# A change to a kernel

A Trainium2 kernel in raw Bass. Each change is traced through the code before it is run; then its result is given, and at the end why.

## The inputs

From the reference program:

~~~python
D_MODEL = 1024
BATCH = 1
SEQ = 512
DEPTH = 2
DEC_BATCH = 8
DEC_SEQ = 1
PAST_LEN = 1024
PAGE_SIZE = 128
N_EVEN = (DEPTH + 1) // 2
N_ODD = DEPTH // 2
EPS = 1e-6
BLOCK = 128
NEG = -1e30
SW_HEADS = 8
SW_KV_HEADS = 2
SW_GROUP = SW_HEADS // SW_KV_HEADS
SW_HEAD_DIM = 64
SW_WINDOW = 128
SW_ROT_DIM = SW_HEAD_DIM // 4
ROPE_THETA = 500000.0
ML_HEADS = 4
ML_QK_DIM = 64
ML_V_DIM = 128
SSD_HEADS = 16
SSD_HEAD_DIM = 64
SSD_INNER = SSD_HEADS * SSD_HEAD_DIM
SSD_GROUPS = 2
SSD_STATE = 128
SSD_CONV = 4
SSD_CONV_DIM = SSD_INNER + 2 * SSD_GROUPS * SSD_STATE
RET_HEADS = 4
RET_QK_DIM = 128
RET_V_DIM = 128
RET_ROPE_THETA = 10000.0
MEM_LEN = 256
MEM_HEADS = 4
MEM_HEAD_DIM = 128
MEM_WIDTH = MEM_HEADS * MEM_HEAD_DIM
FFN_DIM = 4 * D_MODEL
EVEN_IN = sum(EVEN_SIZES)
EVEN_OUT = SW_HEADS * SW_HEAD_DIM + ML_HEADS * ML_V_DIM
ODD_IN = sum(ODD_SIZES)
ODD_OUT = SSD_INNER + RET_HEADS * RET_V_DIM
kernel_name = 'hybrid_swa_mlstm_ssd_retention_decode_step'
~~~

The reference program's inputs, by name, type and shape:

~~~text
x_prompt: float32 [1, 512, 1024]
x_sample: float32 [8, 1, 1024]
cache_mem_k: float32 [2, 8, 256, 4, 128]
cache_mem_v: float32 [2, 8, 256, 4, 128]
cache_swa_k: float32 [1, 8, 128, 2, 64]
cache_swa_v: float32 [1, 8, 128, 2, 64]
state_mlstm_C: float32 [1, 8, 4, 64, 128]
state_mlstm_n: float32 [1, 8, 4, 64]
state_mlstm_m: float32 [1, 8, 4]
state_ssd_conv: float32 [1, 8, 3, 1536]
state_ssd: float32 [1, 8, 16, 64, 128]
state_ret: float32 [1, 8, 4, 128, 128]
mem_prompt: float32 [1, 256, 1024]
norm_mix: float32 [2, 1024]
norm_xattn: float32 [2, 1024]
norm_mem: float32 [2, 1024]
norm_ffn: float32 [2, 1024]
even_w_in: float32 [1, 1024, 2312]
mlstm_gate_bias: float32 [1, 8]
swa_q_norm: float32 [1, 64]
swa_k_norm: float32 [1, 64]
swa_sinks: float32 [1, 8]
mlstm_out_norm: float32 [1, 512]
even_w_out: float32 [1, 1024, 1024]
odd_w_in: float32 [1, 1024, 4624]
ssd_conv_w: float32 [1, 4, 1536]
ssd_conv_b: float32 [1, 1536]
ssd_dt_bias: float32 [1, 16]
ssd_a_log: float32 [1, 16]
ssd_d: float32 [1, 16]
ssd_norm: float32 [1, 1024]
ret_norm: float32 [1, 512]
odd_w_out: float32 [1, 1536, 1024]
mem_wq: float32 [2, 1024, 512]
mem_wk: float32 [2, 1024, 512]
mem_wv: float32 [2, 1024, 512]
mem_q_norm: float32 [2, 128]
mem_k_norm: float32 [2, 128]
mem_wo: float32 [2, 512, 1024]
ffn_w1: float32 [2, 1024, 4096]
ffn_w2: float32 [2, 4096, 1024]
~~~

## The kernel

This version passes the check below. Parts that the changes do not touch are left out, as marked.

~~~python
import math
from contextlib import ExitStack
import numpy as np
import concourse.bass as bass
from concourse import mybir
F32 = mybir.dt.float32
F32R = mybir.dt.float32r
ALU = mybir.AluOpType
ACT = mybir.ActivationFunctionType
AX = mybir.AxisListType
P = 128
D_MODEL, SEQ, NSAMPLE, PAST = 1024, 512, 8, 1024
TOK = SEQ + NSAMPLE
HALF = TOK // 2
DC = D_MODEL // P
NBLK = SEQ // P
# ... lines 17 to 75 left out
    def __init__(self, s):
        self.s, self.seen = s, {}
# ... lines 78 to 81 left out
    def __init__(self, nc, base, size):
        self.nc, self.base, self.size, self.at = nc, base, size, 0
# ... lines 84 to 92 left out
class Core:
# ... lines 94 to 98 left out
        base = size_of_base(nc, arena, size)
# ... lines 100 to 129 left out
        self.ps = ctx.enter_context(nc.psum_tensor("banks", [P, 8, 512], F32))
# ... lines 131 to 148 left out
        self.tiles = []
    def counter(self, name):
        self.n_semaphores += 1
        return Signal(self.ctx.enter_context(self.nc.semaphore(name)))
    def c(self, name, rows=P):
        a, n = COMMON[name]
        return self.const[0:rows, a:a + n]
# ... lines 156 to 160 left out
    def pair(self, j, rows, cols, rhs):
        return [(cols, self.const[0:rows, 2 * j + t:2 * j + t + 1].to_broadcast([rows, 64]), rhs, 64 * t)
                for t in range(2)]
# ... lines 164 to 167 left out
    def onehot(self, h, rows):
        return self.const[0:rows, h:h + 1].to_broadcast([rows, P])
# ... lines 170 to 191 left out
    base = -(-(nc.sbuf_base - size) // 32) * 32
# ... lines 193 to 196 left out
    def __init__(self, k):
        self.k = k
# ... lines 199 to 201 left out
class NextNorm:
    def __init__(self, k, gain, dst, last_read=None):
        self.k, self.gain, self.dst, self.last_read = k, gain, dst, last_read
        self.nth = k.n_norms
        k.n_norms += 1
        self.first, self.adds = self.nth * DC, self.nth * (DC - 1)
    def act(self, act, c):
        k, x = self.k, self.k.x[:, c, :]
        act.activation(self.dst[0][:, c, :], x, ACT.Copy, scale=k.col(self.gain + c)).then_inc(k.norm_high.s, 1)
# ... lines 211 to 233 left out
        for b, (c0, c1) in enumerate(HALVES):
            last = pe.matmul(k.ps[:, 6 + b, 0:HALF], k.c("ones"), k.norm_acc[:, c0:c1], start=True, stop=True)
        last.then_inc(k.square_summed.s, 1)
    def act_rstd(self, act):
# ... lines 238 to 241 left out
        act.activation(k.rstd[:, :], k.rstd[:, :], ACT.Exp, scale=-0.5).then_inc(k.rstd_done.s, 1)
    def rstd_here(self, eng):
        eng.wait_ge(self.k.rstd_done.s, self.nth + 1)
class Gemm(Stage):
    def __init__(self, k, tiles, norm=None):
        super().__init__(k)
        self.norm = norm
        self.base = len(k.tiles)
        self.mine = tiles
        k.tiles += tiles
    def pe(self, pe):
        k, ps = self.k, self.k.ps
        for i, t in enumerate(self.mine):
# ... lines 255 to 268 left out
            for kk in range(nk):
# ... lines 270 to 275 left out
                row = t["k0"] + kk - (t["other_rhs_from"] if kk >= t.get("other_rhs_from", nk) else 0)
# ... lines 277 to 286 left out
        k, ps = self.k, self.k.ps
# ... lines 288 to 323 left out
    pair_of, last_in_pair, last = [], [], {}
# ... lines 325 to 327 left out
        last[pair_of[n]] = n
    return pair_of, last_in_pair
def split_high(k, act, n):
    t = k.tiles[n]
    act.wait_ge(k.w_here[n % RING].s, 16 * k.arrivals[n])
    act.activation(k.w_hi[n % RING][:, 0:t["nk"], 0:t["m"]], k.w_raw[n % RING][:, 0:t["nk"], 0:t["m"]],
                   ACT.Copy).then_inc(k.w_hi_ready.s, 1)
# ... lines 335 to 343 left out
def stream_weights(k, sp, load):
    for n, t in enumerate(k.tiles):
# ... lines 346 to 349 left out
        for (p0, p1), (k0, k1), (c0, c1), src in t["parts"]:
            sp.dma_start(k.w_raw[n % RING][p0:p1, k0:k1, c0:c1], src).then_inc(k.w_here[n % RING].s, 16)
# ... lines 352 to 380 left out
def inside(tiles, i, kk, step):
    tiles[i].setdefault(("pe_at", kk), []).append(step)
def follow(tiles, i, dve=None, act=None, pe=None):
    for key, step in (("dve_after", dve), ("act_after", act), ("pe_before", pe)):
        if step:
            tiles[i].setdefault(key, []).append(step)
class HeadNorm(Stage):
    def __init__(self, k, name, units, mask, features, apply, width=TOK, region=None):
        super().__init__(k)
        self.units, self.mask, self.features, self.apply, self.width = units, mask, features, apply, width
        region = region or k.small
        self.sq = [region(f"{name}_sq{i}", [P, width]) for i in range(2)]
        self.rstd = [region(f"{name}_rstd{i}", [P, width]) for i in range(2)]
        s = k.norm_signals
        self.sq_ready, self.summed, self.rstd_ready, self.rstd_used = s
        self.halves = HALVES if width == TOK else [(0, width)]
        self.first, self.first_unit = k.norm_count
        k.norm_count = (self.first + sum(len(c) for c in units), self.first_unit + len(units))
# ... lines 399 to 415 left out
        for src in self.units[u]:
# ... lines 417 to 421 left out
    def act(self, act):
# ... lines 423 to 426 left out
        for u, chunks in enumerate(self.units):
# ... lines 428 to 435 left out
            act.activation(rstd, rstd, ACT.Exp, scale=-0.5).then_inc(self.rstd_ready.s, 1)
# ... lines 437 to 484 left out
        k, ps = self.k, self.k.ps
# ... lines 486 to 503 left out
        k, ps = self.k, self.k.ps
# ... lines 505 to 519 left out
        for out, src in self.loads:
            sp.dma_start(out, src).then_inc(self.late_here.s, 16)
    def act(self, act):
        for out, src in self.first:
# ... lines 524 to 530 left out
class Rope:
    def __init__(self, k, chunks, table, t):
        self.k, self.chunks, self.table, self.t = k, chunks, table, t
        self.rot, self.free, self.done = k.rope_signals
        self.base = k.n_ropes
        k.n_ropes += len(chunks)
    def pe_rotate(self, pe, i, sig, count):
        pe.wait_ge(sig.s, count)
        if i:
            pe.wait_ge(self.free.s, self.base + i)
        for b, (c0, c1) in enumerate(HALVES):
# ... lines 542 to 544 left out
    def dve_apply(self, dve, i):
        k, x, t = self.k, self.chunks[i], self.t[i % 2][:, :]
        dve.wait_ge(self.rot.s, self.base + i + 1)
        dve.tensor_tensor(two(t), k.ps[:, 6:8, 0:HALF], two(k.lc(self.table, "sin")), ALU.mult)\
           .then_inc(self.free.s, 1)
        k.dve_link(dve.tensor_tensor(x, x, k.lc(self.table, "cos"), ALU.mult))
        dve.tensor_tensor(x, x, t, ALU.add).then_inc(self.done.s, 1)
class Turn(Stage):
    def __init__(self, k, name, items, bank=4, ring=4):
        super().__init__(k)
        self.items, self.bank, self.ring = items, bank, ring
        self.done, self.free = k.turn_signals
        self.base = k.turn_count
        k.turn_count += len(items)
    def pe_item(self, pe, i):
        k, pieces = self.k, self.items[i][0]
        if i >= self.ring:
            pe.wait_ge(self.free.s, self.base + i - self.ring + 1)
        for src, c0 in pieces:
# ... lines 564 to 572 left out
    def ready(self, eng, i):
        eng.wait_ge(self.done.s, self.base + i + 1)
        if i:
            eng.wait_ge(self.free.s, self.base + i)
        return self.items[i][1](self.k.ps[:, self.bank + i % self.ring, :]), self.items[i][2]
    def dve_item(self, dve, i):
        src, dst = self.ready(dve, i)
        dve.tensor_copy(dst, src).then_inc(self.free.s, 1)
    def act_item(self, act, i):
        src, dst = self.ready(act, i)
        act.activation(dst, src, ACT.Copy).then_inc(self.free.s, 1)
# ... lines 584 to 600 left out
        tiles = []
# ... lines 602 to 619 left out
        k, ps = self.k, self.k.ps
# ... lines 621 to 662 left out
class Spread(Stage):
    def __init__(self, k, name, items):
        super().__init__(k)
        self.items = items
        self.full, self.free = k.spread_signals
        self.base = k.spread_count
        k.spread_count += len(items)
    def pe(self, pe):
        for i, (products, _) in enumerate(self.items):
            if i >= 8:
                pe.wait_ge(self.free.s, self.base + i - 7)
# ... lines 674 to 676 left out
    def dve(self, dve):
        for i, (_, take) in enumerate(self.items):
            dve.wait_ge(self.full.s, self.base + i + 1)
            take(dve, self.k.ps[:, i % 8, :]).then_inc(self.free.s, 1)
class Beside:
    def __init__(self, k, which, items, banks):
        self.k, self.items, self.banks = k, items, banks
        self.full, self.free = k.beside_signals[which]
        self.base = k.n_beside[which]
        k.n_beside[which] += len(items)
    def pe(self, pe, i):
        if i >= len(self.banks):
            pe.wait_ge(self.free.s, self.base + i - len(self.banks) + 1)
        bank = self.k.ps[:, self.banks[i % len(self.banks)], :]
        for (c0, c1), lhsT, rhs, row in self.items[i][0]:
            last = pe.matmul(bank[row:row + lhsT.shape[1], c0:c1], lhsT, rhs, start=True, stop=True)
        last.then_inc(self.full.s, 1)
    def take(self, eng, i):
        eng.wait_ge(self.full.s, self.base + i + 1)
        self.items[i][1](eng, self.k.ps[:, self.banks[i % len(self.banks)], :]).then_inc(self.free.s, 1)
def blocks(ap):
    return ap.rearrange("p (n t) -> p n t", t=P)
# ... lines 699 to 706 left out
class QueryKeyNorm:
# ... lines 708 to 734 left out
        for b, (c0, c1) in enumerate(HALVES):
# ... lines 736 to 739 left out
    def act_rstd(self, act, c):
# ... lines 741 to 745 left out
        act.activation(self.rstd[:, :], self.rstd[:, :], ACT.Exp, scale=-0.5).then_inc(self.rstd_ready.s, 1)
# ... lines 747 to 753 left out
    tiles = []
# ... lines 755 to 764 left out
    follow(tiles, 2, pe=k.load.vectors_copied)
# ... lines 766 to 786 left out
def even_turns(k, tiles, swa):
# ... lines 788 to 796 left out
    def store(act, n):
        act.wait_ge(pairs.free.s, pairs.base + 3)
# ... lines 799 to 817 left out
    def first(pe):
        pe.wait_ge(swa.masked.s, 2 * NBLK)
# ... lines 820 to 825 left out
        follow(tiles, t, lambda dve, n, i=i: memory.dve_item(dve, i))
    for i, t in ((1, 15), (3, 16), (5, 17)):
        follow(tiles, t, None, lambda act, n, i=i: memory.act_item(act, i))
class SwaPrompt:
# ... lines 830 to 858 left out
    def pe_scores(self, pe, u):
        k, ps, p, n, kb = self.k, self.k.ps, self.k.proj, u // 2, self.keys(u)
        if u:
            pe.wait_ge(self.masked.s, u)
# ... lines 863 to 871 left out
        k, ps = self.k, self.k.ps
# ... lines 873 to 886 left out
        k, ps, kb = self.k, self.k.ps, self.keys(u)
# ... lines 888 to 895 left out
    def dve_max(self, dve, u):
        k, ps, i = self.k, self.k.ps, u % 2
# ... lines 898 to 903 left out
        dve.tensor_tensor(self.s[i][:, :, :], ps[:, 4:6, :].rearrange("p v (g s) -> p (v g) s", g=2), mask, ALU.add)\
           .then_inc(self.masked.s, 1)
        dve.wait_ge(self.masked.s, u + 1)
# ... lines 907 to 919 left out
        k, ps, c, cols = self.k, self.k.ps, 2 * (u % 2), slice(u // 2 * P, u // 2 * P + P)
# ... lines 921 to 923 left out
    def act_exps(self, act, u):
# ... lines 925 to 929 left out
        act.activation(self.es[i][:, :], self.d[i][:, :], ACT.Exp).then_inc(self.exps.s, 1)
    def act_turned(self, act, u):
        k, ps = self.k, self.k.ps
# ... lines 933 to 938 left out
class SwaSample(Stage):
# ... lines 940 to 966 left out
    def act(self, act):
        k, ps = self.k, self.k.ps
# ... lines 969 to 978 left out
        act.activation(self.es[:, :], self.d[:, :], ACT.Exp).then_inc(self.exps.s, 1)
        for i in range(6):
            self.scales.take(act, i)
    def pe(self, pe):
        k, ps = self.k, self.k.ps
# ... lines 984 to 997 left out
        pe.wait_ge(self.weights.free.s, self.weights.base + 4)
# ... lines 999 to 1010 left out
    def dve(self, dve):
        k, ps, p = self.k, self.k.ps, self.k.proj
# ... lines 1013 to 1017 left out
        spread = lambda t: t[:, :].rearrange("p (b h) -> p b h", b=8)
# ... lines 1019 to 1048 left out
class Log1pExp:
    def __init__(self, k, x, e, u, l, w):
        self.k, self.x, self.e, self.u, self.l, self.w = k, x, e, u, l, w
        self.input, self.exp, self.one_plus, self.log = k.log_signals
        k.n_logs += 1
        self.nth = k.n_logs
    def dve_input(self, dve):
        dve.scalar_tensor_tensor(self.e, self.x, -1.0, self.x, ALU.mult, ALU.min).then_inc(self.input.s, 1)
    def act_exp(self, act):
        act.wait_ge(self.input.s, self.nth)
        act.activation(self.e, self.e, ACT.Exp).then_inc(self.exp.s, 1)
# ... lines 1060 to 1077 left out
    def __init__(self, k):
        self.k = k
        even_small(k)
        k.big.reset(20 * TOK * 4)
        (k.g_i, k.g_f, self.x, self.e, self.u, self.l, self.w, k.g_cum) = (
            k.big(f"gate_{n}", [4, TOK]) for n in ("i_", "f_", "x", "e", "u", "l", "w", "cum"))
        self.log1p = Log1pExp(k, self.x[:, :], self.e[:, :], self.u[:, :], self.l[:, :], self.w[:, :])
        self.here, self.exponents = (k.counter(f"gates_{n}") for n in ("m0_here", "exponents"))
# ... lines 1086 to 1151 left out
class MlstmPrompt(Stage):
    def __init__(self, k):
        super().__init__(k)
        k.small.reset(k.even_kept2)
        k.ml_state = k.small("ml_state", [P, 2, P + 1])
        k.ml_kept = k.small.at
        self.a = [k.small(f"ml_a{i}", [P, 4, P]) for i in range(2)]
        self.kw = [k.small(f"ml_kw{i}", [P, 4, 64]) for i in range(2)]
        self.den = k.small("ml_den", [P, 4, P])
        self.weights, self.st, self.a_ready, self.num, self.state, self.read = (
            k.counter(f"ml_{n}") for n in ("weights", "scores", "weighted", "num", "state", "num_read"))
    def act(self, act):
# ... lines 1164 to 1172 left out
        act.wait_ge(self.state.s, NBLK)
# ... lines 1174 to 1186 left out
    def pe(self, pe):
        k, ps, p = self.k, self.k.ps, self.k.proj
        self.pe_scores(pe, 0)
        for n in range(NBLK):
# ... lines 1191 to 1194 left out
            if n:
                pe.wait_ge(self.state.s, n)
# ... lines 1197 to 1216 left out
        k, ps, c = self.k, self.k.ps, slice(n * P, n * P + P)
# ... lines 1218 to 1224 left out
    def dve(self, dve):
        k, ps, p = self.k, self.k.ps, self.k.proj
# ... lines 1227 to 1231 left out
        for n in range(NBLK):
# ... lines 1233 to 1243 left out
            ins.then_inc(self.state.s, 1)
# ... lines 1245 to 1256 left out
            dve.wait_ge(self.state.s, n + 1)
            dve.wait_ge(self.read.s, n + 1)
class MlstmSample(Stage):
    def __init__(self, k):
        super().__init__(k)
        k.small.reset(k.ml_kept)
        self.c, self.ntok, self.here = k.ml_c, k.ml_n, k.ml_here
        memory_place(k, 0, 20480)
        self.mtok = k.mtok
        k.small.reset(k.ml_kept)
        self.t = k.small("mls_t", [P, 2, 2, P])
        self.nout = k.small("mls_n_out", [8, 2 * P])
        self.n, self.kw, self.prod = (k.small(f"mls_{n}", [P, 2, 8]) for n in ("n", "kw", "prod"))
        self.qz = k.small("mls_q", [P, 8, 2, 2])
        self.den = k.small("mls_den", [P, 2, 2, 8])
        (self.nturn, self.prep, self.vb, self.c_new, self.num) = (
            k.counter(f"mls_{n}") for n in ("n_turned", "prepared", "v_spread", "c_new", "num"))
        self.n_out, self.n_back = k.counter("mls_n_out"), k.counter("mls_n_back")
# ... lines 1275 to 1283 left out
        k, ps = self.k, self.k.ps
# ... lines 1285 to 1306 left out
        k, ps, p = self.k, self.k.ps, self.k.proj
# ... lines 1308 to 1369 left out
    tiles = []
# ... lines 1371 to 1386 left out
class MemLoad(Stage):
    def __init__(self, k, m, layer):
        super().__init__(k)
        k.small.reset()
        self.mtok = k.mtok
        if layer == 0:
            self.sq = [k.small(f"mem_sq{i}", [P, MEM]) for i in range(2)]
        k.big.reset(k.cross_kept)
        m.hm_hi, m.hm_lo = (k.big(f"hm_{n}{layer}", [P, DC, MEM], F32R) for n in ("hi", "lo"))
        self.layer, self.m = layer, m
        self.turned, self.free, self.squared, self.summed = k.mem_signals
# ... lines 1398 to 1411 left out
    def pe(self, pe):
# ... lines 1413 to 1418 left out
        for c in range(DC):
            if c >= 4:
                pe.wait_ge(self.free.s, DC * l + c - 3)
# ... lines 1422 to 1428 left out
    def dve(self, dve):
        k, m, l = self.k, self.m, self.layer
        for c in range(DC):
# ... lines 1432 to 1437 left out
            dve.scalar_tensor_tensor(m.hm_lo[:, c, :], src, g, m.hm_hi[:, c, :].bitcast(F32), ALU.mult,
                                     ALU.subtract).then_inc(self.free.s, 1)
def key_turn(k, tiles, i, m, layer, keys):
# ... lines 1441 to 1443 left out
    def store(act, n):
        act.wait_ge(turn.free.s, turn.base + 2)
# ... lines 1446 to 1451 left out
class Cross(Stage):
    def __init__(self, k, m, layer):
        super().__init__(k)
        k.small.reset()
        self.s = [k.small(f"xa_s{layer}{i}", [P, 4, MEM]) for i in range(2)]
        self.pt = k.small(f"xa_pt{layer}", [P, 4, 2, P])
        self.mx, self.nm, self.den, self.r = (
            [k.small(f"xa_{n}{layer}{i}", [P, 4]) for i in range(2)] for n in ("mx", "nm", "den", "r"))
        self.qz = k.small(f"xs_q{layer}", [P, 4, 256])
        self.pz = k.small(f"xs_p{layer}", [P, 2, 4, 256])
        self.ss, self.o = k.small(f"xs_s{layer}", [P, MEM]), k.small(f"xs_o{layer}", [P, P])
        self.smx, self.snm, self.sden, self.sr = (k.small(f"xs_{n}{layer}", [P, 1]) for n in ("mx", "nm", "den", "r"))
        (self.scores, self.max_ready, self.exps, self.probs, self.turned, self.pt_ready, self.pv, self.out) = k.xa_signals
        (self.ring, self.ring_act, self.ring_dve, self.q_ready, self.s_scores, self.s_max, self.s_exps, self.s_probs,
         self.s_turned, self.s_pt, self.s_pv, self.s_o, self.s_oturn) = k.xs_signals
        self.n0, self.l, self.m = layer * NBLK, layer, m
# ... lines 1468 to 1478 left out
        k, m, ps = self.k, self.m, self.k.ps
# ... lines 1480 to 1486 left out
        k, ps = self.k, self.k.ps
# ... lines 1488 to 1496 left out
        m, ps = self.m, self.k.ps
# ... lines 1498 to 1512 left out
        k, m, ps, b, a = self.k, self.m, self.k.ps, i // 2, i % 2
# ... lines 1514 to 1523 left out
        k, m, ps = self.k, self.m, self.k.ps
# ... lines 1525 to 1531 left out
        ps, l = self.k.ps, self.l
# ... lines 1533 to 1541 left out
        k, ps = self.k, self.k.ps
# ... lines 1543 to 1547 left out
        k, m, ps = self.k, self.m, self.k.ps
# ... lines 1549 to 1557 left out
        k, ps = self.k, self.k.ps
# ... lines 1559 to 1580 left out
        k, ps = self.k, self.k.ps
        dve.wait_ge(self.scores.s, self.n0 + n + 1)
        src = ps[:, 0:2, :].rearrange("p a (b m) -> p (a b) m", b=2)
# ... lines 1584 to 1592 left out
    def dve_out(self, dve, n):
        k, ps = self.k, self.k.ps
        dve.wait_ge(self.pv.s, self.n0 + n + 1)
        cols = slice(n * P, n * P + P)
        split_out(k, dve, k.xa_hi[:, 0:4, cols], k.xa_lo[:, 0:4, cols], blocks(ps[:, 4, :])).then_inc(self.out.s, 1)
# ... lines 1598 to 1609 left out
        k, ps = self.k, self.k.ps
# ... lines 1611 to 1619 left out
        ps = self.k.ps
# ... lines 1621 to 1629 left out
        k, ps = self.k, self.k.ps
# ... lines 1631 to 1655 left out
        ps = self.k.ps
# ... lines 1657 to 1665 left out
        ps = self.k.ps
# ... lines 1667 to 1675 left out
    def act(self, act):
        k, m, ps, l = self.k, self.m, self.k.ps, self.l
        self.ring_copied(act, 16)
        act.activation(m.v_tok[:, 0, :], ps[:, 5, :], ACT.Copy).then_inc(self.ring_act.s, 1)
# ... lines 1680 to 1694 left out
class CrossNorm:
    def __init__(self, k, tiles, first, chunks, buffers, normed=None):
        self.k, self.chunks, self.base = k, chunks, k.n_row_norms
        self.tile0, self.normed = len(k.tiles) + first, normed
        k.n_row_norms += len(chunks)
        self.sq, self.rstd = buffers[0], buffers[1:]
        self.squared, self.summed, self.rstd_ready, self.normed_out = k.row_norm_signals
        for j in range(len(chunks)):
            i = first + j
            if j:
                follow(tiles, i, None, lambda act, n, j=j: self.act_rstd(act, j - 1))
            follow(tiles, i, None, lambda act, n, j=j: self.act_square(act, j))
            follow(tiles, i + 2, pe=lambda pe, j=j: self.pe_sum(pe, j))
            follow(tiles, i + 2, lambda dve, n, j=j: self.dve_norm(dve, j))
        follow(tiles, first + len(chunks), None, lambda act, n: self.act_rstd(act, len(chunks) - 1))
# ... lines 1710 to 1724 left out
        for b, (c0, c1) in enumerate(HALVES if width == TOK else [(0, width)]):
            last = pe.matmul(k.ps[:, 6 + b, 0:c1 - c0], k.c("ones"), self.sq[:, c0:c1], start=True, stop=True)
        last.then_inc(self.summed.s, 1)
    def act_rstd(self, act, j):
# ... lines 1729 to 1732 left out
        rstd, src = self.rstd[j % 2][:, 0:width], self.banks(width)
        k.act_link(act.activation(rstd.rearrange("p (a b) -> p a b", b=src.shape[2]), src, ACT.Ln, scale=1.0 / P,
                                  bias=k.c("eps")))
        act.activation(rstd, rstd, ACT.Exp, scale=-0.5).then_inc(self.rstd_ready.s, 1)
# ... lines 1737 to 1751 left out
    tiles = memory_tiles("mem_wk", m.k_t) + out_tiles
# ... lines 1753 to 1768 left out
        inside(tiles, t, kk, lambda pe, i=i: cross.pe_keys(pe, i))
# ... lines 1770 to 1786 left out
def odd_projection(k, normed):
    w, xn = k.A["odd_w_in"][0], k.xn
    tiles = [gemm_tile(w, [(20 * P, 16)], xn, out_copy(k, k.proj[0:16, O_DT, :]), normed=normed)]
# ... lines 1790 to 1795 left out
    gates, conv = OddGates(k), Conv(k, history)
# ... lines 1797 to 1805 left out
    follow(tiles, 3, conv.dve_history)
    for c in range(12):
        i = 4 + c
        follow(tiles, i, None, lambda act, n, c=c: conv.act_start(act, c))
        follow(tiles, i + 1, lambda dve, n, c=c: conv.dve_taps(dve, c))
        follow(tiles, i + 2, None, lambda act, n, c=c: conv.act_silu(act, c))
# ... lines 1812 to 1819 stand in the diff
        i = 1 + order.index(O_RQ + j)
        inside(tiles, i + 1, 4, lambda pe, j=j, n=len(k.tiles) + i: rope.pe_rotate(pe, j, k.tile_out, n + 1))
        follow(tiles, i, lambda dve, n, j=j: rope.dve_apply(dve, j))
    ssd.rope = rope
    for n in range(NBLK):
        if n:
            ssd.block_start(tiles, 21 + 4 * n, n)
        ssd.block(tiles, 21 + 4 * n, n)
# ... lines 1828 to 1836 left out
    def __init__(self, k, normed):
        self.normed = normed
        k.small.reset((k.small.size - 12 * (24 + 11) * 4 - 64) // 32 * 32)
        k.conv_free = k.small.at
        k.hist, k.tail = k.small("conv_hist", [P, 12, 24]), k.small("conv_tail", [P, 12, 11])
        super().__init__(k, "conv_history",
                         [([(k.conv_old[:, c * P:c * P + P], 24 * c) for c in range(12)],
                           lambda b: b[:, 0:288].rearrange("p (c r) -> p c r", c=12), k.hist[:, :, :])], 6)
# ... lines 1845 to 1848 left out
class OddTurn(Turn):
    def __init__(self, k):
        items = [([(k.tail[:, 4 * g + i, :], i * P) for i in range(4)], lambda b: b[0:11, 0:512],
                  k.conv_new[:, 512 * g:512 * g + 512]) for g in range(3)]
        items += [([(k.ssd_state[:, 2 * j:2 * j + 2, :].rearrange("p a b -> p (a b)"), (j - 4 * a) * P)
                    for j in range(4 * a, 4 * a + 4)], lambda b: blocks(b[:, 0:512]), k.ssd_out[:, 4 * a:4 * a + 4, :])
                  for a in range(2)]
        items.append(([(k.proj[:, O_B + i, SEQ:TOK], i * P) for i in range(4)], lambda b: b[0:8, 0:512], k.bc_s[:, :]))
        super().__init__(k, "odd_turn", items)
    def act(self, act):
        k = self.k
        super().act(act)
        act.wait_ge(self.free.s, self.base + len(self.items))
# ... lines 1862 to 1866 left out
class Conv:
    def __init__(self, k, history):
        self.k, self.history = k, history
        self.acc = [k.small(f"conv_acc{i}", [P, TOK]) for i in range(3)]
        self.prod = k.small("conv_prod", [P, 3, 12, 8])
        assert k.small.at <= k.conv_free
        self.started, self.acc_ready, self.silu = (k.counter(f"conv_{n}") for n in ("last_tap", "taps", "silu"))
    def act_start(self, act, c):
        k = self.k
        if c >= 3:
            act.wait_ge(self.silu.s, c - 2)
        act.activation(self.acc[c % 3][:, :], k.proj[:, O_X + c, :], ACT.Copy, scale=k.col(V_CW + 36 + c))\
           .then_inc(self.started.s, 1)
    def act_silu(self, act, c):
        k = self.k
        act.wait_ge(self.acc_ready.s, c + 1)
        act.activation(k.proj[:, O_X + c, :], self.acc[c % 3][:, :], ACT.Silu, bias=k.col(V_CB + c))\
           .then_inc(self.silu.s, 1)
    def dve_history(self, dve, n):
        k = self.k
        dve.wait_ge(self.history.free.s, self.history.base + 1)
# ... lines 1888 to 1905 left out
class OddGates:
# ... lines 1907 to 1909 left out
        k.cum = k.small("ssd_cum", [16, TOK])
        k.ecum = k.small("ssd_ecum", [16, TOK])
# ... lines 1912 to 1928 left out
        self.e_ready = k.counter("ssd_ecum_ready")
# ... lines 1930 to 1933 left out
    def act_exp(self, act, n):
        act.activation(self.a[:, :], self.k.a_log[:, :], ACT.Exp).then_inc(self.a_ready.s, 1)
# ... lines 1936 to 1951 left out
    def dve_sums(self, dve, n):
        k, x, w = self.k, self.x[:, :], self.w[:, :]
        for b in range(NBLK):
            c = slice(b * P, b * P + P)
            dve.tensor_tensor_scan(k.cum[:, c], x[:, c], w[:, c], 0.0, ALU.add, ALU.add)
# ... lines 1957 to 1963 stand in the diff
        for b in range(NBLK):
            dve.tensor_scalar(k.dg[:, b, :], k.c("ident", 16)[:, 0:16], k.ecum[:, b * P + P - 1:b * P + P], None, ALU.mult)
        pairs = k.c("ident", 16)[:, 0:16].rearrange("p (j t) -> p t j", t=2)
# ... lines 1967 to 1969 left out
        place = self.of_pair[:, :].unsqueeze(2).to_broadcast([16, 8, 8])
        for out, row in ((k.dt_placed, k.dt), (k.ec_placed, k.ecum)):
            dve.tensor_tensor(out[:, :, :], row[:, SEQ:TOK].unsqueeze(1).to_broadcast([16, 8, 8]), place, ALU.mult)
        dve.tensor_scalar(k.d_placed[:, :], self.of_pair[:, :], k.d_skip[:, :], None, ALU.mult)
def odd_spread(k, tiles, first):
    columns = lambda rows: [((16 * n, 16 * n + 16), rows[:, n * P:n * P + P], k.c("ident", 16)[:, 0:16], 0)
                            for n in range(NBLK)]
    items = [(columns(k.dt), lambda dve, b: dve.tensor_copy(k.dt_col[:, :, :],
                                                            b[:, 0:64].rearrange("p (n h) -> p n h", n=NBLK))),
             (columns(k.cum), lambda dve, b: dve.tensor_scalar(k.ncum_col[:, :, :], b[:, 0:64]
# ... lines 1980 to 1983 left out
    halves = lambda placed, n: [((0, n), k.parity[:, t:t + 1].to_broadcast([16, 64]), placed, 64 * t) for t in range(2)]
    take = lambda dst: lambda dve, b: dve.tensor_copy(dst, b[:, 0:64].rearrange("p (j b) -> p j b", j=8))
    items.append((halves(k.dt_placed[:, :, :], 64), take(k.dt_pair[:, :, :])))
    items.append((halves(k.ec_placed[:, :, :], 64), take(k.ec_s[:, :, :])))
    items.append((halves(k.d_placed[:, :], 8), lambda dve, b: dve.tensor_copy(k.d_pair[:, :], b[:, 0:8])))
    spread = Beside(k, 0, items, (4, 5))
# ... lines 1990 to 1995 stand in the diff
    k.rk_tok, k.rv_tok = k.small("rk_tok", [P, NBLK, 512]), None
    k.rv_s = k.small("rv_s", [8, 512])
# ... lines 1998 to 2002 left out
    for base, dst in ((O_RK, k.rk_tok), (O_RV, k.rv_tok)):
        for h in range(4):
            items.append(([(p[:, base + h, n * P:n * P + P], n * P) for n in range(NBLK)],
                          lambda b: blocks(b[:, 0:512]), dst[:, :, h * P:h * P + P]))
    items.append(([(p[:, O_RV + h, SEQ:TOK], h * P) for h in range(4)], lambda b: b[0:8, 0:512], k.rv_s[:, :]))
    return Turn(k, "ret_turn", items)
class RetPrompt(Stage):
# ... lines 2010 to 2024 left out
        self.scores, self.a_ready, self.o, self.state = (k.counter(f"ret_{n}") for n in ("scores", "a", "o", "state"))
    def pe_scores(self, pe, n):
        k, ps, p, c = self.k, self.k.ps, self.k.proj, slice(n * P, n * P + P)
# ... lines 2028 to 2032 left out
    def pe(self, pe):
        k, ps = self.k, self.k.ps
        self.pe_scores(pe, 0)
        for n in range(NBLK):
# ... lines 2037 to 2039 left out
            if n:
                pe.wait_ge(self.state.s, n)
# ... lines 2042 to 2050 left out
    def dve(self, dve):
        k, ps, p = self.k, self.k.ps, self.k.proj
# ... lines 2053 to 2063 left out
        for n in range(NBLK):
# ... lines 2065 to 2075 left out
            ins.then_inc(self.state.s, 1)
            dve.wait_ge(self.state.s, n + 1)
    def act(self, act):
# ... lines 2079 to 2085 left out
        act.wait_ge(self.state.s, NBLK)
# ... lines 2087 to 2089 left out
    def __init__(self, k):
        super().__init__(k)
        k.small.reset(k.ret_kept)
        self.t = [k.small(f"rets_t{i}", [P, 4, P]) for i in range(2)]
        k.mid.reset(8192)
        self.qz, self.out = k.mid("rets_q", [P, 4, 256]), k.mid("rets_out", [P, P])
        self.vb, self.r_new, self.o = (k.counter(f"rets_{n}") for n in ("v_spread", "r_new", "o"))
        self.placed, self.copied, self.turned = k.sample_signals
# ... lines 2098 to 2103 left out
        k, ps, p = self.k, self.k.ps, self.k.proj
# ... lines 2105 to 2125 left out
        k, ps, p = self.k, self.k.ps, self.k.proj
# ... lines 2127 to 2143 left out
    def __init__(self, k, name, chunks):
        super().__init__(k)
        self.chunks = chunks
        self.mean = k.counter(f"{name}_mean")
# ... lines 2148 to 2166 left out
def ret_norm(k):
# ... lines 2168 to 2173 left out
    def apply(dve, u, rstd):
        x = k.proj[:, O_RQ + u, :]
        k.dve_link(dve.scalar_tensor_tensor(x, x, k.col(V_RETN + u), rstd, ALU.mult, ALU.mult))
        k.dve_link(dve.tensor_tensor(x, x, k.proj[:, O_RG + u, :], ALU.mult))
# ... lines 2178 to 2185 stand in the diff
        self.bt = [k.small(f"ssd_bt{i}", [P, 2 * P]) for i in range(2)]
        self.xw = k.small("ssd_xw", [P, 16, 64])
        assert k.small.at <= k.conv_free
        k.small.reset(at)
        k.mid.reset(2 * DC * TOK * 4)
# ... lines 2191 to 2244 stand in the diff
        last.then_inc(self.xturn.s, 1)
    def pe_b_c(self, pe, n):
        k, ps, p, c = self.k, self.k.ps, self.k.proj, slice(n * P, n * P + P)
        pe.wait_ge(self.xdt_ready.s, n + 1)
        for g in range(2):
            pe.transpose(ps[:, 6, g * P:g * P + P], p[:, O_B + g, c], k.c("ident"))
# ... lines 2251 to 2267 stand in the diff
        last.then_inc(self.y_state.s, 1)
    def pe_y(self, pe, n):
        k, ps = self.k, self.k.ps
        pe.wait_ge(self.w_ready.s, n + 1)
        if n:
            pe.wait_ge(self.y_scaled.s, n)
        for h in range(16):
            j = h // 2
            last = pe.matmul(ps[64 * (h % 2):64 * (h % 2) + 64, 4 + j // 4, (j % 4) * P:(j % 4) * P + P],
                             self.xdt[n % 2][:, h, :], self.l[n % 2][:, h, :], start=True, stop=True)
        last.then_inc(self.y.s, 1)
# ... lines 2279 to 2286 stand in the diff
        last.then_inc(self.added.s, 1)
    def act_exps(self, act, n, quarters):
        k, l = self.k, self.l[n % 2]
        for q in quarters:
            act.wait_ge(self.masked.s, 4 * n + q + 1)
            for h in range(4 * q, 4 * q + 4):
                ins = act.activation(l[:, h, :], l[:, h, :], ACT.Exp, bias=k.ncum_col[:, n, h:h + 1])
            ins.then_inc(self.l_ready.s, 1)
    def act_b(self, act, n):
        act.wait_ge(self.b_c.s, n + 1)
# ... lines 2297 to 2314 stand in the diff
        for g in range(2):
            ins = dve.tensor_tensor(self.xdt[n % 2][:, 8 * g:8 * g + 8, :],
                                    ps[:, 6 + g, :].rearrange("p (h d) -> p h d", h=8),
                                    k.dt_col[:, n, 8 * g:8 * g + 8].unsqueeze(2).to_broadcast([P, 8, 64]), ALU.mult)
        ins.then_inc(self.xdt_ready.s, 1)
# ... lines 2320 to 2326 stand in the diff
        ins.then_inc(self.y_scaled.s, 1)
    def dve_weights(self, dve, n):
        k, l, xdt = self.k, self.l[n % 2], self.xdt[n % 2]
        dve.wait_ge(self.l_ready.s, 4 * n + 4)
        dve.wait_ge(self.xdt_ready.s, n + 1)
        k.dve_link(dve.tensor_tensor(self.xw[:, :, :], xdt[:, :, :], l[:, :, P - 1:P].to_broadcast([P, 16, 64]),
                                     ALU.mult))
        dve.wait_ge(self.bt_ready.s, n + 1)
# ... lines 2335 to 2337 left out
        ins.then_inc(self.w_ready.s, 1)
    def dve_out(self, dve, n):
        k, ps, p, c = self.k, self.k.ps, self.k.proj, slice(n * P, n * P + P)
        dve.wait_ge(self.y.s, n + 1)
        for a in range(2):
            t, y = self.t[:, 4 * a:4 * a + 4, :], blocks(ps[:, 4 + a, :])
            if n:
                if a == 0:
                    dve.wait_ge(self.y_scaled.s, n)
# ... lines 2347 to 2356 left out
        dve.wait_ge(self.added.s, n + 1)
# ... lines 2358 to 2360 left out
        ins.then_inc(self.state.s, 1)
class SsdSample(Gemm):
    def __init__(self, k):
        memory_place(k, 1, 19680)
        self.mtok = k.mtok
        k.small.reset(k.odd_kept)
        self.xdt, self.y = k.small("ssds_xdt", [P, 8, 8]), k.small("ssds_y", [P, 8, 8])
        k.mid.reset(12 * TOK * 4)
        self.t = [k.mid(f"ssds_t{i}", [P, 8, P]) for i in range(2)]
        self.u = [k.mid(f"ssds_u{i}", [P, 8, P]) for i in range(2)]
        self.bc, self.scaled, self.s_new, self.free = (k.counter(f"ssds_{n}") for n in ("bc", "scaled", "s_new", "bc_free"))
        w = k.A["odd_w_out"][0]
        tiles = [gemm_tile(w, [(m * P, P)], (k.y_hi, k.y_lo), out_residual(k, m), k0=8, nk=4) for m in range(DC)]
        for b in range(NSAMPLE):
            follow(tiles, b, pe=lambda pe, b=b: self.pe_spread(pe, b))
            follow(tiles, b, lambda dve, n, b=b: self.dve_step(dve, b), lambda act, n, b=b: self.act_step(act, b))
        super().__init__(k, tiles)
# ... lines 2378 to 2399 left out
    def pe_spread(self, pe, b):
        k = self.k
        if b >= 2:
            pe.wait_ge(self.free.s, b - 1)
        pe.matmul(k.ps[:, 6 + b % 2, :], k.onehot(b, 8), k.bc_s[:, :], start=True, stop=True).then_inc(self.bc.s, 1)
    def dve_step(self, dve, b):
        k = self.k
        four = lambda t: t.rearrange("p (g j) n -> p g j n", g=2)
        row = lambda i: k.ps[:, 6 + b % 2, 256 * i:256 * i + 256].rearrange("p (g n) -> p g n", g=2).unsqueeze(2)\
# ... lines 2409 to 2415 left out
        dve.tensor_tensor(four(u), four(st), row(1), ALU.mult).then_inc(self.free.s, 1)
        dve.wait_ge(self.free.s, b + 1)
        self.last = dve.tensor_reduce(self.y[:, :, b:b + 1], u, AX.X, ALU.add)
# ... lines 2419 to 2426 left out
class SsdNorm(Stage):
    def __init__(self, k):
        super().__init__(k)
        k.small.reset(k.odd_kept)
        self.sq = [k.small(f"ssd_sq{i}", [P, TOK]) for i in range(2)]
        k.ssd_rstd_at = k.small.at
        k.ssd_rstd = [k.small(f"ssd_rstd{i}", [P, TOK]) for i in range(2)]
        k.ssd_rstd_end = k.small.at
        self.gated, self.squared, self.high, self.summed = (
            k.counter(f"ssd_{n}") for n in ("gated", "squared", "high", "summed"))
# ... lines 2437 to 2445 left out
    def act(self, act):
        k, p = self.k, self.k.proj
        for c in range(8):
            act.wait_ge(self.gated.s, c + 1)
            act.activation(k.y_hi[:, c, :], p[:, O_X + c, :], ACT.Copy, scale=k.col(V_SSDN + c)).then_inc(self.high.s, 1)
# ... lines 2451 to 2495 left out
class Emit(Stage):
    def __init__(self, k, ffn):
        super().__init__(k)
        k.big.reset()
        self.y = k.big("y_tok", [P, NBLK, D_MODEL])
        k.big.reset(2 * DC * TOK * 4)
        self.ys = k.big("ys_tok", [NSAMPLE, D_MODEL])
        self.turned, self.free = k.turn_signals
        self.base = k.turn_count
        k.turn_count += DC
        self.tiles = len(k.tiles) - DC
        mine = len(ffn.mine) - DC
        for c in range(DC - 1):
            ffn.mine[mine + c + 1][("pe_at", 4)] = [lambda pe, c=c: self.pe_turn(pe, c)]
            follow(ffn.mine, mine + c + 1, None, lambda act, n, c=c: self.act_copy(act, c))
    def pe_turn(self, pe, c):
        k, ps = self.k, self.k.ps
        pe.wait_ge(k.tile_out.s, self.tiles + c + 1)
        if c:
            pe.wait_ge(self.free.s, self.base + c)
# ... lines 2516 to 2519 left out
    def act_copy(self, act, c):
# ... lines 2521 to 2525 left out
        act.activation(self.y[:, :, c * P:c * P + P], blocks(ps[:, 6, :]), ACT.Copy).then_inc(self.free.s, 1)
        if c % 4 == 3:
            act.wait_ge(self.free.s, self.base + c + 1)
# ... lines 2529 to 2534 left out
def program(nc, A, C, O):
    with ExitStack() as ctx:
# ... lines 2537 to 2547 left out
        k.row_norm_signals = [k.counter(f"row_norm_{n}") for n in ("squared", "summed", "rstd", "normed")]
        k.log_signals = [k.counter(n) for n in ("minus_abs", "exp_ready", "one_plus_exp", "log_ready")]
# ... lines 2550 to 2555 stand in the diff
        k.xa_signals = [k.counter(f"xa_{n}") for n in ("scores", "max", "exps", "probs", "turned", "pt", "pv", "out")]
        k.xs_signals = [k.counter(f"xs_{n}") for n in ("ring", "ring_act", "ring_dve", "q", "scores", "max", "exps",
# ... lines 2558 to 2563 left out
        for n, t in enumerate(k.tiles):
# ... lines 2565 to 2568 left out
        def _(sp):
            stream_weights(k, sp, stages[0])
        @block.gpsimd
        def _(pool):
            split_low(k, pool)
        @block.tensor
        def _(pe):
# ... lines 2576 to 2580 left out
        def _(dve):
# ... lines 2582 to 2586 left out
        def _(act):
# ... lines 2588 to 2619 left out
~~~

## The check

Each version is built for the chip and then run in the instruction-level simulator with its race detector on. The run must end, and the outputs must be finite and agree with the reference within bounds. A version can fail by a data race, a semaphore race, a deadlock, NaN or inf, wrong values, a read of memory that it has not written, or a refusal by the build. The simulator fills memory that was never written with NaN and refuses most reads of bytes that still belong to an earlier tile.

## Change 1, to the kernel above

~~~diff
--- before.py
+++ after.py
@@ -1812,8 +1812,8 @@
     for t in tiles:
         t["pairs"] = 2
     follow(tiles, 18, None, lambda act, n: k.nc.scalar.preload_act_table_set("natural_log_exp_and_others"))
-    odd_spread(k, tiles, 17)
-    ssd = SsdPrompt(k, conv)
+    spread = odd_spread(k, tiles, 17)
+    ssd = SsdPrompt(k, conv, spread)
     ssd.block_start(tiles, 21, 0)
     rope = Rope(k, [k.proj[:, c, :] for c in range(O_RQ, O_RV)], ODD, gates.rope_t)
     for j in range(8):
@@ -1957,7 +1957,11 @@
         dve.tensor_copy(k.cum[:, SEQ:TOK], x[:, SEQ:TOK]).then_inc(self.cum_ready.s, 1)
     def act_ecum(self, act, n):
         act.wait_ge(self.cum_ready.s, 1)
-        act.activation(self.k.ecum[:, :], self.k.cum[:, :], ACT.Exp).then_inc(self.e_ready.s, 1)
+        k = self.k
+        act.activation(k.ecum[:, :], k.cum[:, :], ACT.Exp).then_inc(self.e_ready.s, 1)
+        act.wait_ge(self.e_ready.s, 1)
+        for i, src in enumerate((k.cum, k.ecum)):
+            act.dma_start(k.sums[i], src[:, :]).then_inc(k.sums_stored.s, 16)
     def dve_block_decay(self, dve, n):
         k = self.k
         dve.wait_ge(self.e_ready.s, 1)
@@ -1990,6 +1994,7 @@
     for i in range(6):
         inside(tiles, first + i // 2, 1 + 4 * (i % 2), lambda pe, i=i: spread.pe(pe, i))
         follow(tiles, first + i // 2 - 1, lambda dve, n, i=i: spread.take(dve, i))
+    return spread
 def ret_turn(k):
     p = k.proj
     k.small.reset(k.odd_kept)
@@ -2178,8 +2183,8 @@
         return split_out(k, dve, k.y_hi[:, 8 + u, :], k.y_lo[:, 8 + u, :], x)
     return RetNorm(k, "ret_norm", [[k.proj[:, O_RQ + u, :]] for u in range(4)], k.c("ones"), P, apply)
 class SsdPrompt:
-    def __init__(self, k, conv):
-        self.k, self.conv = k, conv
+    def __init__(self, k, conv, gates_spread):
+        self.k, self.conv, self.gates_spread = k, conv, gates_spread
         at = k.small.at
         k.small.reset(k.ssd_prompt_at)
         self.l = [k.small(f"ssd_l{i}", [P, 16, P]) for i in range(2)]
@@ -2191,54 +2196,43 @@
         self.xdt = [k.mid(f"ssd_xdt{i}", [P, 16, 64]) for i in range(2)]
         k.ssd_state = k.mid("ssd_state", [P, 16, 64])
         self.t = k.mid("ssd_t", [P, 8, P])
-        (self.xturn, self.xdt_ready, self.b_c, self.bt_ready, self.seg, self.masked, self.l_ready, self.w_ready,
-         self.y, self.y_state, self.y_scaled, self.added, self.state, self.spread, self.ec_ready) = (
+        (self.xturn, self.xdt_ready, self.b_c, self.bt_ready, self.masked, self.l_ready, self.w_ready,
+         self.y, self.y_state, self.y_scaled, self.added, self.state) = (
             k.counter(f"ssd_{n}") for n in (
-                "x_turned", "xdt", "b_c", "bt", "seg", "masked", "l", "w", "y", "y_state", "y_scaled", "added", "state",
-                "ec_spread", "ec"))
+                "x_turned", "xdt", "b_c", "bt", "masked", "l", "w", "y", "y_state", "y_scaled", "added", "state"))
     def block_start(self, tiles, t, n):
+        if n == 0:
+            follow(tiles, t - 2, None, lambda act, _: self.act_sums(act, 0))
+            follow(tiles, t - 1, None, lambda act, _: self.act_sums(act, 1))
+        elif n + 1 < NBLK:
+            follow(tiles, t - 1, None, lambda act, _: self.act_sums(act, n + 1))
         for q in range(2):
-            inside(tiles, t, 0, lambda pe, q=q: self.pe_exponents(pe, n, q))
             follow(tiles, t - 1, lambda dve, _, q=q: self.dve_mask(dve, n, q))
         follow(tiles, t - 1, None, lambda act, _: self.act_exps(act, n, (0, 1)))
+        if n:
+            follow(tiles, t - 1, None, lambda act, _: self.act_ec(act, n))
     def block(self, tiles, t, n):
         inside(tiles, t, 5, lambda pe: self.pe_x(pe, n))
         follow(tiles, t - 1, lambda dve, _: self.dve_xdt(dve, n))
         for q in (2, 3):
-            inside(tiles, t, 4 + q, lambda pe, q=q: self.pe_exponents(pe, n, q))
             follow(tiles, t - 1, lambda dve, _, q=q: self.dve_mask(dve, n, q))
         inside(tiles, t + 1, 0, lambda pe: self.pe_b_c(pe, n))
         if n:
-            inside(tiles, t + 1, 1, lambda pe: self.pe_ec(pe, n, 0))
             inside(tiles, t + 1, 3, lambda pe: self.pe_state(pe, n))
-            inside(tiles, t + 1, 6, lambda pe: self.pe_ec(pe, n, 1))
-            follow(tiles, t, None, lambda act, _: self.act_ec(act, n, 0))
         follow(tiles, t, None, lambda act, _: self.act_b(act, n))
         follow(tiles, t, None, lambda act, _: self.act_exps(act, n, (2, 3)))
         if n:
-            follow(tiles, t, None, lambda act, _: self.act_ec(act, n, 1))
             follow(tiles, t, lambda dve, _: self.dve_carried(dve, n))
         follow(tiles, t + 1, lambda dve, _: self.dve_weights(dve, n))
         inside(tiles, t + 2, 5, lambda pe: self.pe_y(pe, n))
         inside(tiles, t + 2, 6, lambda pe: self.pe_added(pe, n))
         follow(tiles, t + 2, lambda dve, _: self.dve_out(dve, n))
-    def pe_exponents(self, pe, n, q):
-        k, c = self.k, slice(n * P, n * P + P)
-        if n == 0 and q == 0:
-            pe.wait_ge(self.conv.silu.s, 12)
-        if q >= 2:
-            pe.wait_ge(self.masked.s, 4 * n + q - 1)
-        elif n:
-            pe.wait_ge(self.state.s, n)
-        for i in range(4):
-            last = pe.matmul(k.ps[:, 4 + q % 2, i * P:i * P + P], k.onehot(4 * q + i, 16), k.cum[:, c], start=True,
-                             stop=True)
-        last.then_inc(self.seg.s, 1)
     def pe_x(self, pe, n):
         k, ps, p, c = self.k, self.k.ps, self.k.proj, slice(n * P, n * P + P)
         if n:
             pe.wait_ge(self.state.s, n)
         else:
+            pe.wait_ge(self.conv.silu.s, 12)
             pe.wait_ge(self.rope.free.s, self.rope.base + 8)
         for j in range(8):
             last = pe.transpose(ps[:, 6 + j // 4, (j % 4) * P:(j % 4) * P + P], p[:, O_X + j, c], k.c("ident"))
@@ -2251,17 +2245,9 @@
         for g in range(2):
             last = pe.matmul(ps[:, 6, (2 + g) * P:(3 + g) * P], p[:, O_B + g, c], p[:, O_C + g, c], start=True, stop=True)
         last.then_inc(self.b_c.s, 1)
-    def pe_ec(self, pe, n, a):
-        k, c = self.k, slice(n * P, n * P + P)
-        if a:
-            pe.wait_ge(self.ec_ready.s, 2 * n - 1)
-        for j in range(4):
-            for (c0, c1), lhsT, rhs, row in k.pair(4 * a + j, 16, (j * P, j * P + P), k.ecum[:, c]):
-                last = pe.matmul(k.ps[row:row + 64, 7, c0:c1], lhsT, rhs, start=True, stop=True)
-        last.then_inc(self.spread.s, 1)
     def pe_state(self, pe, n):
         k = self.k
-        pe.wait_ge(self.masked.s, 4 * n + 4)
+        pe.wait_ge(self.state.s, n)
         for j in range(8):
             last = pe.matmul(k.ps[:, 4 + j // 4, (j % 4) * P:(j % 4) * P + P], k.ssd_state[:, 2 * j:2 * j + 2, :],
                              k.proj[:, O_C + j // 4, n * P:n * P + P], start=True, stop=True)
@@ -2279,8 +2265,6 @@
     def pe_added(self, pe, n):
         k = self.k
         pe.wait_ge(self.bt_ready.s, n + 1)
-        if n:
-            pe.wait_ge(self.ec_ready.s, 2 * n)
         for g in range(2):
             last = pe.matmul(k.ps[:, 6 + g, :], self.bt[n % 2][:, g * P:g * P + P], self.xw[:, 8 * g:8 * g + 8, :],
                              start=True, stop=True)
@@ -2297,18 +2281,27 @@
         if n >= 2:
             act.wait_ge(self.added.s, n - 1)
         act.activation(self.bt[n % 2][:, :], self.k.ps[:, 6, 0:2 * P], ACT.Copy).then_inc(self.bt_ready.s, 1)
-    def act_ec(self, act, n, a):
-        act.wait_ge(self.spread.s, 2 * n - 1 + a)
-        if a == 0:
-            act.wait_ge(self.state.s, n)
-        act.activation(self.t[:, 4 * a:4 * a + 4, :], blocks(self.k.ps[:, 7, :]), ACT.Copy).then_inc(self.ec_ready.s, 1)
+    def act_sums(self, act, n):
+        k = self.k
+        if n == 0:
+            act.wait_ge(k.sums_stored.s, 32)
+            act.wait_ge(self.gates_spread.free.s, self.gates_spread.base + 6)
+            act.wait_ge(self.conv.silu.s, 12)
+        elif n >= 2:
+            act.wait_ge(self.y.s, n - 1)
+        act.dma_start(self.l[n % 2][:, :, :], k.sums[0][:, n * P:n * P + P].unsqueeze(0).to_broadcast([P, 16, P]))\
+           .then_inc(k.sums_here[n % 2].s, 16)
+    def act_ec(self, act, n):
+        k = self.k
+        act.wait_ge(self.state.s, n)
+        for t in range(2):
+            src = k.sums[1].rearrange("(j t) n -> t j n", t=2)[t][:, n * P:n * P + P]
+            act.dma_start(self.t[64 * t:64 * t + 64, :, :], src.unsqueeze(0).to_broadcast([64, 8, P]))\
+               .then_inc(k.ec_here.s, 16)
     def dve_mask(self, dve, n, q):
-        k = self.k
-        dve.wait_ge(self.seg.s, 4 * n + q + 1)
-        if n >= 2 and q == 0:
-            dve.wait_ge(self.y.s, n - 1)
-        dve.tensor_tensor(self.l[n % 2][:, 4 * q:4 * q + 4, :], blocks(k.ps[:, 4 + q % 2, :]),
-                          k.c("causal").unsqueeze(1).to_broadcast([P, 4, P]), ALU.add).then_inc(self.masked.s, 1)
+        k, l = self.k, self.l[n % 2][:, 4 * q:4 * q + 4, :]
+        dve.wait_ge(k.sums_here[n % 2].s, 16 * (n // 2) + 16)
+        dve.tensor_tensor(l, l, k.c("causal").unsqueeze(1).to_broadcast([P, 4, P]), ALU.add).then_inc(self.masked.s, 1)
     def dve_xdt(self, dve, n):
         k, ps = self.k, self.k.ps
         dve.wait_ge(self.xturn.s, n + 1)
@@ -2320,7 +2313,7 @@
     def dve_carried(self, dve, n):
         k = self.k
         dve.wait_ge(self.y_state.s, n)
-        dve.wait_ge(self.ec_ready.s, 2 * n)
+        dve.wait_ge(k.ec_here.s, 32 * n)
         for a in range(2):
             t = self.t[:, 4 * a:4 * a + 4, :]
             ins = dve.tensor_tensor(t, t, blocks(k.ps[:, 4 + a, :]), ALU.mult)
@@ -2550,6 +2543,9 @@
         k.turn_signals, k.turn_count = (k.counter("turned"), k.counter("turn_copied")), 0
         k.spread_signals, k.spread_count = (k.counter("spread"), k.counter("spread_free")), 0
         k.sample_signals = [k.counter(f"sample_{n}") for n in ("queries_placed", "result_copied", "turned")]
+        k.sums = nc.dram_tensor("ssd_sums", (2, 16, TOK), F32, kind="Internal").ap()
+        k.sums_stored, k.ec_here = (k.counter(f"ssd_{n}") for n in ("sums_stored", "ec_here"))
+        k.sums_here = [k.counter(f"ssd_sums_here{i}") for i in range(2)]
         k.ssd_here, k.odd_here = k.counter("ssd_states_here"), k.counter("odd_constants_here")
         k.mem_here, k.keys_here, k.values_here = (k.counter(n) for n in ("memory_here", "keys_here", "values_here"))
         k.mem_signals = [k.counter(f"mem_{n}") for n in ("turned", "split", "squared", "summed")]
~~~

### Trace

1. The hunks in order.
   - `odd_spread` now returns its `Beside`, and `SsdPrompt` receives it.
   - `act_ecum` gains two ACT-queue DMAs, `cum` and `ecum` into DRAM `k.sums[0..1]`, on `sums_stored`.
   - The `seg`, `spread` and `ec_ready` counters go, with `pe_exponents` (banks 4, 5) and `pe_ec` (bank 7).
   - `block_start` and `block` are rescheduled; `conv.silu` moves into `pe_x`.
   - `pe_state` waits on `state` and no longer on `masked`; `pe_added` loses its `ec_ready` wait.
   - `act_sums` fills `l[n % 2]` by a broadcast DMA, and `act_ec` fills `self.t` by two DMAs.
   - `dve_mask` adds causal in place; `dve_carried` waits on `ec_here`.
   - A DRAM tensor (2, 16, TOK) and four counters are added.

2. Can the store read unfinished sums? `cum` is finished at `cum_ready`, which ACT waits for before its Exp. The Exp increments `e_ready`, and `act.wait_ge(self.e_ready.s, 1)` stands before both DMAs. Each DMA covers all of [16, 520], the scans filling 0:512 and the copy 512:520. Both stores add 16, and `act_sums(0)` waits for 32, the full count of both. The Trainium skill's DMA page warns that an intermediate value shared by two transfers proves nothing; 32 here is the total, so it closes. `act_sums(1)` and every later load follow that wait on the same sequencer.

3. Do the loads put the right numbers in place? `k.sums[0][:, n*P:n*P+P]` is [16,128], broadcast to [128,16,128], so `l[:, h, :]` holds row h of `cum` on every partition, which the onehot matmul gave. For `ec`, `"(j t) n -> t j n"` at t picks rows 2j+t, giving [8,128], broadcast to 64 partitions at 64t. The old `pair(j)` took column 2j+t to row 64t, the same map. Partitions are dim 0 of each destination, the last dim is contiguous, and zero steps occur only on the source, which the DMA page allows. F32 goes to F32, so no cast is asked of the ACT queue. Legal.

4. Semaphore values of `sums_here`. Block 0 takes sem0 to 16 and block 2 to 32; blocks 1 and 3 do the same on sem1. `dve_mask` waits for 16·(n//2)+16, so 16, 16, 32, 32. Could block 2's increments meet block 0's wait? `act_sums(2)` waits `y >= 1`, and `pe_y(0)` needs `w_ready`, hence `l_ready` 4, hence all four masks after load 0 landed. Ordered. `ec_here` rises by 32 per n and is awaited at 32, 64, 96; the pair for n=2 is issued after `state >= 2`, behind `dve_carried(1)`. Closed.

5. Are all loads issued? `block_start` n=0 issues 0 and 1, n=1 issues 2, n=2 issues 3, and n=3 issues none. Each of four blocks gets exactly one.

6. Reuse of `l` and `t`. Old `dve_mask` waited on `y >= n-1` for n >= 2; `act_sums` now holds that. For n=2, `y >= 1` covers `pe_y(0)`, and `dve_weights(0)` precedes it through `w_ready`. Did the lost DVE wait also protect `xdt[n % 2]`? `dve_out(n-2)` itself waits `y >= n-1` earlier on DVE, so `dve_xdt(n)` stays behind `pe_y(n-2)`. For `t`, `act_ec(n)` waits `state >= n`, the last increment of `dve_out(n-1)`.

7. PSUM. Bank 7 was guarded in `pe_added` by `ec_ready` only against the `pe_ec` copies; those are gone. Its reader `dve_xdt` is passed by `xdt_ready` in `pe_b_c`. Bank 6 is passed by `bt_ready` and, through the earlier `pe_y`, by `w_ready`. Banks 4 and 5: `pe_state(n)` waits `state >= n`, after `dve_out(n-1)` read them; `pe_y(n)` waits `y_scaled >= n`. For n=0 the first writer is now `pe_y(0)`, behind `w_ready` 1, which DVE gives after all six spread takes. `ssd_state` is read under the same `state` wait.

8. Lost waits of `pe_exponents`. `conv.silu >= 12` is now in `pe_x` for n=0, before the transposes of O_X. The `state` wait for n > 0 was already in `pe_x`.

9. Deadlock. ACT after tile 19 waits for spread free 6. Item 5 is issued inside tile 19 at step 5 and taken by DVE after tile 18; its PE bank wait needs earlier takes only. `silu` 12 is ACT's own step after tile 17. After tile 24, `act_sums(2)` needs `pe_y(0)`, placed in tile 23, and `act_ec(1)` needs `dve_out(0)`, placed after tile 23 with `pe_added(0)` in tile 23. The old `act_exps(0,(0,1))`, after tile 20, depended on PE work in tile 21, further ahead than any of these. No cycle shows.

10. What lies under `l` when the first loads arrive? `k.small.reset(k.ssd_prompt_at)` overlays gate and convolution temporaries. Old code wrote `l[0]` from DVE after tile 20 and `l[1]` after tile 24; the DMAs come after tiles 19 and 20. Convolution accumulators end at `silu` 12, and `conv_prod` ends with the taps before `acc_ready`. `hist` and `tail` lie beyond `conv_free` by the assert. The placed gate rows are read by PE before their takes, so free 6 covers them and the earlier DVE gate work.

11. Does `gates.rope_t` also lie there? DVE may still run `rope.dve_apply` after tile 20, and nothing in `act_sums` waits for rope. The allocation line is left out. `block_start(tiles, 21, 0)` is registered ahead of the rope loop, so any rope step after tile 20 used to follow the first half of `l[0]`; that half at least cannot hold such a live `rope_t`. The upper half and `l[1]` stay undetermined by the printed lines, which show no overlap.

12. Weighing. Values, counts, bank order and issue order all close. One counter is added net (four in, three out); 256 is the skill's limit and the total is not printed. The riskiest access is the early DMA into `l[1]`, closed by `spread.free` base+6 and `conv.silu` 12 for the temporaries that are visible; `rope_t` is the remaining doubt and would show as a data race. The forecast is that the version passes.

Verdict before the run: it passes the check (chance of passing: 77 in 100).

### Result

The version passed the check.

## Why change 1 passed

A near version failed with a semaphore race:

~~~text
SemaphoreRace: DVE (I-16982) waits for semaphore $146 ssd_sums_here >= 16, which can be met by Activation (I-19271) (incremented it to 16) and also by Activation (I-19275) (incremented it to 32): on hardware the wait may pass after either.
~~~

From that version to this one:

~~~diff
--- before.py
+++ after.py
@@ -2291,5 +2291,5 @@
             act.wait_ge(self.y.s, n - 1)
         act.dma_start(self.l[n % 2][:, :, :], k.sums[0][:, n * P:n * P + P].unsqueeze(0).to_broadcast([P, 16, P]))\
-           .then_inc(k.sums_here.s, 16)
+           .then_inc(k.sums_here[n % 2].s, 16)
     def act_ec(self, act, n):
         k = self.k
@@ -2301,5 +2301,5 @@
     def dve_mask(self, dve, n, q):
         k, l = self.k, self.l[n % 2][:, 4 * q:4 * q + 4, :]
-        dve.wait_ge(k.sums_here.s, 16 * n + 16)
+        dve.wait_ge(k.sums_here[n % 2].s, 16 * (n // 2) + 16)
         dve.tensor_tensor(l, l, k.c("causal").unsqueeze(1).to_broadcast([P, 4, P]), ALU.add).then_inc(self.masked.s, 1)
     def dve_xdt(self, dve, n):
@@ -2545,5 +2545,6 @@
         k.sample_signals = [k.counter(f"sample_{n}") for n in ("queries_placed", "result_copied", "turned")]
         k.sums = nc.dram_tensor("ssd_sums", (2, 16, TOK), F32, kind="Internal").ap()
-        k.sums_stored, k.sums_here, k.ec_here = (k.counter(f"ssd_{n}") for n in ("sums_stored", "sums_here", "ec_here"))
+        k.sums_stored, k.ec_here = (k.counter(f"ssd_{n}") for n in ("sums_stored", "ec_here"))
+        k.sums_here = [k.counter(f"ssd_sums_here{i}") for i in range(2)]
         k.ssd_here, k.odd_here = k.counter("ssd_states_here"), k.counter("odd_constants_here")
         k.mem_here, k.keys_here, k.values_here = (k.counter(n) for n in ("memory_here", "keys_here", "values_here"))
~~~

`block_start` puts two loads on the ACT queue early: `act_sums(0)` and `act_sums(1)`, after consecutive tiles. Between them ACT waits for nothing that shows the first has landed (`n == 1` takes neither branch), so both can be in flight. The near version counted both on one `sums_here`, and DVE waited for `16 * n + 16`.

Its message names that wait, `>= 16`, and two Activation increments that can meet it, I-19271 (to 16) and I-19275 (to 32), likely loads 0 and 1. The deciding rule is in the message and in the Trainium skill's DMA page: completion is not FIFO per issuing engine, and two transfers in flight need a semaphore each when a wait counts only one of them.

`then_inc(k.sums_here[n % 2].s, 16)` with the wait `16 * (n // 2) + 16` gives each `l` slot its own count. Load 2 shares a semaphore with load 0, but it waits for `y >= 1`. `pe_y(0)` gives that only after `w_ready`, `l_ready` 4 and the masks that waited for load 0. Load 3 is held behind load 1 by `y >= 2` likewise.

`sums_stored` and `ec_here` do carry two transfers each, but they are awaited only at full totals: 32, and 32n. The next `ec` pair is issued after `state >= n`, behind the earlier `dve_carried`.

The trace in hindsight. The forecast was right. Step 4 decided it: waits of 16, 16, 32, 32 on two semaphores, with `y >= 1` holding load 2 behind the masks of block 0. It did not spell out that loads 0 and 1 are in flight together, which is why one shared semaphore fails. Steps 10 and 11 rested partly on left-out allocation lines. The pass shows that the simulator found no race between the early `l` loads and older data, `rope_t` included, and that the build accepted the counter total left open in step 12. It settles nothing about the chip.

To carry over. When a change prefetches into alternating buffers by DMA, check whether two loads can be in flight on one semaphore; a partial count is safe only if the next increment on that semaphore is held back until the earlier wait has passed, or until the increments which that wait counts have been made.
